# A change to a kernel

A Trainium2 kernel in raw Bass. Each change is traced through the code before it is run; then its result is given, and at the end why.

## The inputs

From the reference program:

~~~python
D_MODEL = 1024
BATCH = 1
SEQ = 512
DEPTH = 1
CHUNK = 64
EPS = 1e-6
ATTN_HEADS = 16
ATTN_KV_HEADS = 4
HEAD_DIM = 64
WINDOW = 128
WINDOW_CHUNKS = WINDOW // CHUNK
ROPE_THETA = 10000.0
Q_W = ATTN_HEADS * HEAD_DIM
KV_W = ATTN_KV_HEADS * HEAD_DIM
SSD_INNER = 2 * D_MODEL
SSD_HEAD_DIM = 64
SSD_HEADS = SSD_INNER // SSD_HEAD_DIM
SSD_GROUPS = 4
SSD_HPG = SSD_HEADS // SSD_GROUPS
SSD_STATE = 128
SSD_CONV = 4
BC_W = SSD_GROUPS * SSD_STATE
SSD_CONV_DIM = SSD_INNER + 2 * BC_W
D_FF = 2816
FFN_CONV = 3
IN_WIDTHS = (Q_W, KV_W, KV_W, SSD_INNER, SSD_CONV_DIM, SSD_HEADS, D_MODEL, D_MODEL)
D_IN = sum(IN_WIDTHS)
kernel_name = "hybrid_swa_sink_ssd_convffn_block"
_drawn_inputs = setup_inputs
def setup_inputs(seed: int = 0) -> dict:
    key = jax.random.key(seed)
    ks = jax.random.split(key, 24)
    nrm = lambda k, shape, scale: jax.random.normal(k, shape, jnp.float32) * scale
    gain = lambda k, n: 1.0 + nrm(k, (DEPTH, n), 0.05)
    dt0 = jnp.exp(jax.random.uniform(ks[6], (DEPTH, SSD_HEADS), jnp.float32,
                                     math.log(1e-3), math.log(1e-1)))
    offsets = jax.random.randint(ks[1], (BATCH, 1), 0, 4096, dtype=jnp.int32)
    return {
        "x": nrm(ks[0], (BATCH, SEQ, D_MODEL), 1.0),
        "positions": offsets + jnp.arange(SEQ, dtype=jnp.int32)[None, :],
        "mix_pre_norm": gain(ks[2], D_MODEL),
        "w_in": nrm(ks[3], (DEPTH, D_MODEL, D_IN), D_MODEL ** -0.5),
        "attn_sinks": nrm(ks[4], (DEPTH, ATTN_HEADS), 0.5),
        "ssd_conv_w": nrm(ks[5], (DEPTH, SSD_CONV, SSD_CONV_DIM), SSD_CONV ** -0.5),
        "ssd_conv_b": nrm(ks[7], (DEPTH, SSD_CONV_DIM), 0.02),
        "ssd_dt_bias": dt0 + jnp.log(-jnp.expm1(-dt0)),
        "ssd_a_log": jnp.log(jax.random.uniform(ks[8], (DEPTH, SSD_HEADS), jnp.float32, 1.0, 16.0)),
        "ssd_d": 1.0 + nrm(ks[9], (DEPTH, SSD_HEADS), 0.05),
        "ssd_norm": gain(ks[10], SSD_INNER),
        "w_attn_out": nrm(ks[11], (DEPTH, Q_W, D_MODEL), Q_W ** -0.5),
        "w_ssd_out": nrm(ks[12], (DEPTH, SSD_INNER, D_MODEL), SSD_INNER ** -0.5),
        "w_out": nrm(ks[13], (DEPTH, D_MODEL, D_MODEL), D_MODEL ** -0.5),
        "mix_post_norm": gain(ks[14], D_MODEL),
        "ffn_pre_norm": gain(ks[15], D_MODEL),
        "w_up": nrm(ks[16], (DEPTH, D_MODEL, 2 * D_FF), D_MODEL ** -0.5),
        "ffn_conv_w": nrm(ks[17], (DEPTH, FFN_CONV, 2 * D_FF), FFN_CONV ** -0.5),
        "ffn_conv_b": nrm(ks[18], (DEPTH, 2 * D_FF), 0.02),
        "w_down": nrm(ks[19], (DEPTH, D_FF, D_MODEL), D_FF ** -0.5),
        "ffn_post_norm": gain(ks[20], D_MODEL),
    }
def setup_inputs(seed=0):
    import zlib
    import numpy as np
    out = dict(_drawn_inputs(seed))
    spreads = {}
    factors = {'attn_sinks': 8.0, 'ffn_conv_b': 3.464}
    for name, (base, spread) in spreads.items():
        noise = np.random.default_rng([zlib.crc32(name.encode()), seed]).standard_normal(out[name].shape)
        drawn = base * np.exp(spread * noise) if base else spread * noise
        out[name] = __import__('jax').numpy.asarray(drawn.astype(out[name].dtype))
    for name, factor in factors.items():
        out[name] = (out[name] * factor).astype(out[name].dtype)
    return out
~~~

## The kernel

This version passes the check below. Parts that the changes do not touch are left out, as marked.

~~~python
from contextlib import ExitStack
import concourse.bass as bass
from concourse import mybir
F32 = mybir.dt.float32
F32R = mybir.dt.float32r
I32 = mybir.dt.int32
ALU = mybir.AluOpType
ACT = mybir.ActivationFunctionType
AX_X = mybir.AxisListType.X
P = 128
EPS = 1e-6
ROPE_THETA = 10000.0
# ... lines 13 to 16 left out
def hybrid_block(nc, x, positions, mix_pre_norm, w_in, attn_sinks, ssd_conv_w, ssd_conv_b, ssd_dt_bias,
                 ssd_a_log, ssd_d, ssd_norm, w_attn_out, w_ssd_out, w_out, mix_post_norm,
                 ffn_pre_norm, w_up, ffn_conv_w, ffn_conv_b, w_down, ffn_post_norm, out):
    S, D = x.shape[1], x.shape[2]
    NT, KD = S // P, D // P
# ... lines 22 to 24 left out
    QW, KW = QH * HD, HD
# ... lines 26 to 39 left out
    FF = w_down.shape[1]
    KF = FF // P
# ... lines 42 to 49 left out
    N_D = N_C2 + 3 * NG
    N_E = N_D + KD // 2
    N_F = N_E + KF
    w_in, w_at, w_so = w_in[0], w_attn_out[0], w_ssd_out[0]
    w_o, w_u, w_d = w_out[0], w_up[0], w_down[0]
    x2, out2 = x[0], out[0]
    ctx = ExitStack()
    with ctx:
        def sb(name, shape, dt=F32, where=ctx):
            return where.enter_context(nc.sbuf_tensor(name, shape, dt))
        def sem(name):
            return ctx.enter_context(nc.semaphore(name))
# ... lines 62 to 66 left out
        oT = sb("oT", [P, KD, S])
        yT = sb("yT", [P, KI, S])
        ident = sb("ident", [P, P])
        par = sb("par", [P, 2, P])
        small = sb("small", [P, 64])
# ... lines 72 to 76 left out
        prow = sb("prow", [P, 3, P], where=gctx)
# ... lines 78 to 92 left out
        rtmp = sb("rtmp", [P, QW + KW], where=gctx)
        va = sb("va", [P, NT + 1, HD], where=gctx)
        qT = sb("qT", [P, 2, S], where=gctx)
        kT = sb("kT", [P, S], where=gctx)
        conv = sb("conv", [P, 6, S], where=gctx)
        tanh_c = sb("tanh_c", [P, 2, S], where=gctx)
        b_tok = sb("b_tok", [P, S], where=gctx)
# ... lines 100 to 121 left out
        def two(v):
            return v.rearrange("p a b -> p (a b)")
        rhi = sb("rhi", [P, KF, S], F32R)
        rlo = sb("rlo", [P, KF, S], F32R)
        gt = sb("gt", [P, 2, S])
# ... lines 127 to 132 stand in the diff
        ps = ctx.enter_context(nc.psum_tensor("ps", [P, 8, 512], F32))
        S_ = {}
        for name in (
            "x_in0", "x_in1", "x_in2", "x_in3", "consts_in", "par_in", "par2_in", "posT_ok", "pool_c", "loaded0", "loaded1", "hi_done", "lo_done", "blk_done",
            "act_chain", "dve_chain", "pool_chain", "xsq", "rstd", "xn", "xT_mm", "u_plain", "uhi_ok", "u_ok", "u2_ok", "yv_zero", "parT_mm", "par_ok",
# ... lines 138 to 144 left out
            "mg_hi", "mg_lo", "mg_lo2", "res_in", "out_mm", "d_sq", "d_rstd", "d_h", "h_sq", "h_rstd", "hn_ok", "hT_mm", "h_plain", "h_hi", "h_ok",
            "up_mm", "ftap", "fconv", "ftanh", "f_ok", "fhi_ok", "flo_ok", "fpar_ok", "dn_mm", "e_sq", "e_rstd", "e_ok", "stored",
# ... lines 147 to 152 left out
        def bank(b, n=512):
            return ps[:, b, 0:n]
        def plain(t):
            return two(work[:, 2 * t:2 * t + 2, :]).rearrange("p (k c) -> p k c", k=KD)
        def tile_done(eng, G, f):
            if f % 2 == 0:
                eng.wait_ge(s["conv_mm"], G * 3 + (f // 2 + 1))
            else:
                eng.wait_ge(s["blk_done"], G * PER_G + (3 + f // 2))
# ... lines 162 to 165 left out
        def _(sp):
            def put(n, pieces):
                if n >= 2:
                    sp.wait_ge(s["lo_done"], n - 1)
                for dst, src in pieces:
                    sp.dma_start(dst, src).then_inc(loaded[n % 2], 64 // len(pieces))
            def rows_of(w, k0, nk, c0, width):
                return w[k0 * P:(k0 + nk) * P, c0:c0 + width].rearrange("(k p) n -> p k n", p=P)
            for t in range(2):
                sp.dma_start(xin[:, t, :], x2[t * P:(t + 1) * P, :]).then_inc(x_in[t], 16)
            for k in range(TAPS):
                sp.dma_start(prow[k * XT:(k + 1) * XT, 0, :], ssd_conv_w[0, k].rearrange("(t c) -> t c", c=P)).then_inc(s["par_in"], 16)
            at = TAPS * XT
            for v in (ssd_conv_b[0], mix_pre_norm[0]):
                n = v.shape[0] // P
                sp.dma_start(prow[at:at + n, 0, :], v.rearrange("(t c) -> t c", c=P)).then_inc(s["par_in"], 16)
                at += n
            sp.dma_start(posi[:, :], positions[0].rearrange("(t c) -> t c", c=P)).then_inc(s["par_in"], 16)
            for t in range(2, NT):
                sp.dma_start(xin[:, t, :], x2[t * P:(t + 1) * P, :]).then_inc(x_in[t], 16)
            def late_parameters():
                rows = ffn_conv_w[0].rearrange("k (t c) -> (k t) c", c=P)
                sp.dma_start(prow[:, 2, :], rows[0:P]).then_inc(s["par2_in"], 16)
                at = 0
                for v in (ssd_norm[0], ffn_pre_norm[0], ffn_conv_b[0]):
                    n = v.shape[0] // P
                    sp.dma_start(prow[at:at + n, 1, :], v.rearrange("(t c) -> t c", c=P)).then_inc(s["par2_in"], 16)
                    at += n
                sp.dma_start(prow[at:at + FTAPS * 2 * KF - P, 1, :], rows[P:]).then_inc(s["par2_in"], 16)
            for g in range(NG):
# ... lines 196 to 204 left out
                if g == 0:
                    for j, v in enumerate((ssd_dt_bias, ssd_a_log, ssd_d)):
                        sp.dma_start(hp[:, j, :], v[0].partition_broadcast(P)).then_inc(s["consts_in"], 16)
                    sp.dma_start(sinks[:, :], attn_sinks[0].partition_broadcast(P)).then_inc(s["consts_in"], 16)
# ... lines 209 to 227 left out
            for b in range(KD // 2):
                put(N_D + b, [(raw[b % 2].rearrange("p (k n) -> p k n", k=2), rows_of(w_o, 2 * b, 2, 0, D))])
                if b == 0:
                    sp.wait_ge(s["split_lo"], KD + KI)
                    sp.dma_start(resid, x2.rearrange("(t p) d -> p t d", p=P)).then_inc(s["res_in"], 16)
                if b == KD // 2 - 1:
                    sp.wait_ge(s["mg_lo"], KD - 2)
                    sp.dma_start(normw[:, 0, :], mix_post_norm[0].partition_broadcast(P)).then_inc(s["res_in"], 16)
                    sp.dma_start(normw[:, 1, :], ffn_post_norm[0].partition_broadcast(P)).then_inc(s["res_in"], 16)
            for j in range(KF):
# ... lines 238 to 247 stand in the diff
            def link(ins):
                chain[0] += 1
                ins.then_inc(s["pool_chain"], 1)
                pool.wait_ge(s["pool_chain"], chain[0])
            for t_, v in ((ident, 0.0), (tri, 1.0), (above_f, 1.0)):
                link(pool.memset(t_[:, :], v))
            link(pool.memset(small[:, 0:1], -0.5))
# ... lines 255 to 258 left out
            pool.affine_select(out=ident[:, :], in_=ident[:, :], compare_op=ALU.not_equal, fill=1.0, base=0,
# ... lines 260 to 264 left out
            def inverse_root(dst, ssum, scale, done):
                pool.tensor_scalar(dst, ssum, scale, EPS, ALU.mult, ALU.add).then_inc(s["pool_c"], 1)
                count[0] += 1
                pool.wait_ge(s["pool_c"], count[0])
                pool.tensor_tensor(dst, dst, small[:, 0:1], ALU.pow).then_inc(s[done], 1)
            count = [HALF + 3]
            def root_x(t):
                pool.wait_ge(s["xsq"], t + 1)
                inverse_root(small[:, 8 + t:9 + t], small[:, 4 + t:5 + t], 1.0 / D, "rstd")
# ... lines 274 to 279 left out
            link(pool.tensor_tensor(r3(w0[:, 0:NA]), small[:, 12:16].unsqueeze(2).to_broadcast([P, NT, HALF]),
                                    inv[:, :].unsqueeze(1).to_broadcast([P, NT, HALF]), ALU.mult))
            link(pool.tensor_scalar(w1[:, 0:NA], w0[:, 0:NA], 1.0 / 6.283185307179586, MAGIC, ALU.mult, ALU.add))
            link(pool.tensor_scalar(w1[:, 0:NA], w1[:, 0:NA], -MAGIC, None, ALU.add))
# ... lines 284 to 293 left out
            pool.tensor_scalar(w0[:, NA:2 * NA], w1[:, NA:2 * NA], -1.0, 1.5707963267948966, ALU.mult, ALU.add).then_inc(s["ang_ok"], 1)
# ... lines 295 to 300 left out
            def group(i, p):
# ... lines 302 to 313 left out
                for t in range(NT):
# ... lines 315 to 330 left out
                    pool.tensor_scalar(small[:, 20:21], small[:, 16:17], 1.0 / (4 * XW), EPS, ALU.mult,
                                       ALU.add).then_inc(s["pool_c"], 1)
                    pool.wait_ge(s["pool_c"], T + (base + 1))
                    pool.wait_ge(s["yn_ok"], T)
                    pool.tensor_tensor(small[:, 17:18], small[:, 20:21], small[:, 0:1], ALU.pow).then_inc(s["yrstd"], 1)
            with pool.Fori(0, NG // 2) as i:
                group(i, 0)
                group(i, 1)
            count[0] = base + NG * NT
# ... lines 340 to 355 stand in the diff
                act.wait_ge(loaded[sl], landed)
                if n_next is not None:
                    act.wait_ge(s["blk_done"], n_next)
                act.activation(whi[sl][:, 0:width] if into is None else into, raw[sl][:, 0:width], ACT.Copy).then_inc(s["hi_done"], 1)
            def square_x(t):
                act.wait_ge(x_in[t], 16)
                act.activation(junk[:, t * D:(t + 1) * D], xin[:, t, :], ACT.Square,
                               accum_out=small[:, 4 + t:5 + t]).then_inc(s["xsq"], 1)
# ... lines 364 to 369 left out
            act.wait_ge(s["parT_mm"], 2)
            NCP = (TAPS + 1) * XT
            act.activation(par[:, 0, NCP:P], ps[:, 7, NCP:P], ACT.Copy).then_inc(s["par_ok"], 1)
            act.activation(par[:, 0, 0:NCP], ps[:, 7, 0:NCP], ACT.Copy, scale=0.5).then_inc(s["par_ok"], 1)
            act.activation(small[:, 12:16], ps[:, 7, P:P + NT], ACT.Copy).then_inc(s["posT_ok"], 1)
# ... lines 375 to 379 left out
            act.wait_ge(s["parT_mm"], 4)
            act.activation(par[:, 1, 0:KI], ps[:, 3, 0:KI], ACT.Copy, scale=0.5).then_inc(s["par_ok"], 1)
            act.activation(par[:, 1, KI:NR1], ps[:, 3, KI:NR1], ACT.Copy).then_inc(s["par_ok"], 1)
            act.activation(fcw[:, :, :].rearrange("p k t -> p (k t)")[:, 0:P], ps[:, 3, NR1:NR1 + P], ACT.Copy).then_inc(s["par_ok"], 1)
# ... lines 384 to 391 left out
            def group(i, p):
# ... lines 393 to 403 left out
                def turn_y(t, first_tile, b):
                    act.activation(yT[:, bass.ds(first_tile, 4), t * P:(t + 1) * P],
                                   bank(b).rearrange("p (f c) -> p f c", f=4), ACT.Copy).then_inc(s["yT_sb"], 1)
                def tok(f):
                    act.wait_ge(s["tok_mm"], G * 5 + (f + 1))
                    if f == 0:
                        act.activation(b_tok[:, :], bank(0), ACT.Copy).then_inc(s["tok_sb"], 1)
# ... lines 411 to 421 left out
                for t in range(NT):
                    if t < NT - 1:
                        act.wait_ge(s["qkv_mm"], G * (NT - 1) + (t + 1))
                    else:
                        act.wait_ge(s["blk_done"], G * PER_G + 2)
# ... lines 427 to 429 left out
                    act.activation(va[0:64, t, :], ps[0:64, t, vc], ACT.Copy).then_inc(s["va_ok"], 1)
                    act.activation(va[64:128, t + 1, :], ps[64:128, t, vc], ACT.Copy).then_inc(s["va_ok"], 1)
                    act.activation(qkv_sb[:, t, :], bank(t, QKV), ACT.Copy).then_inc(s["qkv_sb"], 1)
# ... lines 433 to 457 left out
                act.activation(dec[:, :, :, :].rearrange("p a t h -> p (a t h)"), bank(3, 3 * NT * SH), ACT.Exp).then_inc(s["decay_ok"], 1)
# ... lines 459 to 464 left out
                for t in range(NT):
# ... lines 466 to 487 left out
                    else:
                        act.wait_ge(s["blk_done"], G * PER_G + PER_G)
                    act.wait_ge(s["zg_ok"], T)
                    act.wait_ge(s["wsq"], T)
                    act.activation(tanh_z[:, :], bank(t % 2), ACT.Tanh, scale=0.5).then_inc(s["ztanh"], 1)
# ... lines 493 to 496 left out
                    act.activation(pT[:, :, :].rearrange("p h l -> p (h l)"), bank(4), ACT.Copy).then_inc(s["pT_sb"], 1)
                    act.wait_ge(s["o_mm"], T + 1)
                    act.activation(oT[:, bass.ds(G * 2, 2), t * P:(t + 1) * P],
                                   bank(4, 2 * P).rearrange("p (f c) -> p f c", f=2), ACT.Copy, scale=0.5).then_inc(s["o_sb"], 1)
                    act.wait_ge(s["w_ok"], T + 1)
                    act.activation(tanh_z[:, :], yv[:, :], ACT.Square, accum_out=small[:, 16:17]).then_inc(s["wsq"], 1)
# ... lines 503 to 507 left out
            for k in range(KD):
                act.activation(rhi[:, KD + k, :], oT[:, k, :], ACT.Copy).then_inc(s["split_hi"], 1)
            act.wait_ge(s["yT_mm"], NG * NT + 1)
            act.activation(yT[:, KI - 4:KI, (NT - 1) * P:S], bank(7).rearrange("p (f c) -> p f c", f=4), ACT.Copy).then_inc(s["yT_sb"], 1)
# ... lines 512 to 514 left out
            def gate_a(i, first=False):
# ... lines 516 to 518 left out
                for m in range(2):
                    if m == 0:
                        act.wait_ge(s["ga_mm"], i + 1)
                    else:
                        act.wait_ge(s["blk_done"], n + 1)
                    act.wait_ge(s["at_ok"], i * 2)
                    act.activation(tga[m], bank(m), ACT.Tanh, scale=0.5).then_inc(s["ga_tanh"], 1)
# ... lines 526 to 530 left out
            act.wait_ge(s["blk_done"], N_C2)
            for k in range(KD, KI):
                act.activation(rhi[:, k, :], yT[:, k, :], ACT.Copy, scale=par[:, 1, SN + k:SN + k + 1]).then_inc(s["split_hi"], 1)
            with act.Fori(0, NG // 2) as i:
                for q in range(6):
# ... lines 536 to 538 left out
                    if j == 0:
                        for m in range(2):
                            if m == 0:
                                act.wait_ge(s["gb_mm"], i * 2 + (r + 1))
                            else:
                                act.wait_ge(s["blk_done"], n + 1)
                            act.wait_ge(s["so_ok"], i * 4 + 2 * r)
                            act.activation(tga[m], bank(4 + m), ACT.Tanh, scale=0.5).then_inc(s["gb_tanh"], 1)
            act.wait_ge(s["blk_done"], N_D - 2)
            for k in range(KD):
                act.wait_ge(s["so_ok"], k + 1)
                act.activation(uhi[:, k, :], oT[:, k, :], ACT.Copy).then_inc(s["mg_hi"], 1)
# ... lines 551 to 553 left out
                act.wait_ge(s["h_plain"], t + 1)
                act.activation(uhi[:, :, t * P:(t + 1) * P], plain(t), ACT.Copy).then_inc(s["h_hi"], 1)
            def out_square(t):
                if t < NT - 1:
# ... lines 558 to 568 stand in the diff
                act.activation(two(work[:, 2 * t:2 * t + 2, :]), resid[:, t, :], ACT.Copy,
                               scale=small[:, 36 + t:37 + t]).then_inc(s["hn_ok"], 1)
            for b in range(1, KD // 2):
                hi_of(N_D + b)
            hi(0, 64 * (N_E // 2 + 1), N_D, into=ahead_hi[0])
# ... lines 574 to 589 stand in the diff
                hi(q, 64 * (N_E // 2 + 2), N_E - 1 + q)
            def up(i, first=False):
                for q in range(2):
                    n = i * 2 + (N_E + q)
# ... lines 594 to 596 left out
                    for v in range(2):
                        if v == 0:
                            act.wait_ge(s["up_mm"], J + 1)
                        else:
                            act.wait_ge(s["blk_done"], n + 1)
                        act.activation(work[:, v, :], bank(2 * q + v), ACT.Identity, scale=fpar[:, q, FTAPS - 1, v:v + 1],
                                       bias=fpar[:, q, FTAPS, v:v + 1]).then_inc(s["ftap"], 1)
                    if not first:
                        hi(q, 64 * (i + ((N_E + q + 2) // 2 + 1)), n + 1)
                    act.wait_ge(s["fconv"], J + 1)
                    act.activation(work[:, 2, :], work[:, 0, :], ACT.Tanh).then_inc(s["ftanh"], 1)
                    act.wait_ge(s["f_ok"], J + 1)
                    act.activation(rhi[:, bass.ds(J, 1), :], work[:, 3:4, :], ACT.Copy).then_inc(s["fhi_ok"], 1)
            up(0, True)
            with act.Fori(1, KF // 2) as i:
# ... lines 612 to 624 stand in the diff
            def link(ins):
                links["n"] += 1
                ins.then_inc(s["dve_chain"], 1)
                dve.wait_ge(s["dve_chain"], links["base"] + links["n"])
            def lo(sl, done, width=BLK, h=None, into=None):
                dve.wait_ge(s["hi_done"], done)
# ... lines 631 to 638 left out
            dve.wait_ge(s["par_in"], 16 * 7)
            link(dve.tensor_copy(rtmp[0:NT, 0:P], posi[:, :]))
            def weigh(t, turned, weight, done):
                dve.wait_ge(s[turned], t + 1)
                dve.tensor_tensor(plain(t), two(ps[:, 2 * t:2 * t + 2, :]).rearrange("p (k c) -> p k c", k=KD),
                                  weight.unsqueeze(2).to_broadcast([P, KD, P]), ALU.mult).then_inc(s[done], 1)
            def rest(t, hi_name, done, n=KD):
                dve.wait_ge(s[hi_name], t + 1)
                c = slice(t * P, (t + 1) * P)
                dve.tensor_tensor(ulo[:, 0:n, c], plain(t)[:, 0:n, :], uhi[:, 0:n, c].bitcast(F32), ALU.subtract).then_inc(s[done], 1)
            for t in range(NT + 2):
                if t < NT:
                    dve.wait_ge(s["rstd"], t + 1)
                    dve.tensor_scalar(xin[:, t, :], xin[:, t, :], small[:, 8 + t:9 + t], None, ALU.mult).then_inc(s["xn"], 1)
# ... lines 653 to 671 left out
            def group(i, p):
# ... lines 673 to 686 left out
                def silu(f):
                    dve.wait_ge(s["tanhed"], G * 6 + (f + 1))
                    dve.scalar_tensor_tensor(out=conv[:, f, :], in0=tanh_c[:, f % 2, :], scalar=1.0, in1=conv[:, f, :],
                                             op0=ALU.add, op1=ALU.mult).then_inc(s["silu_ok"], 1)
# ... lines 691 to 723 left out
                link(dve.tensor_scalar(dtw[:, 3, :], dtw[:, 2, :], 2.0, None, ALU.add))
# ... lines 725 to 728 left out
                for d in range(15, 1, -2):
                    link(dve.scalar_tensor_tensor(out=dtw[:, 3, :], in0=dtw[:, 3, :], scalar=1.0 / d, in1=dtw[:, 5, :],
                                                  op0=ALU.add, op1=ALU.mult))
                link(dve.scalar_tensor_tensor(out=dtw[:, 3, :], in0=dtw[:, 3, :], scalar=1.0, in1=dtw[:, 4, :],
                                              op0=ALU.add, op1=ALU.mult))
                link(dve.tensor_scalar(dtw[:, 0, :], dtw[:, 0, :], 0.0, None, ALU.max))
                dts = dt_s[:, :, :].rearrange("p t h -> p (t h)")
                link(dve.scalar_tensor_tensor(out=dts, in0=dtw[:, 3, :], scalar=2.0, in1=dtw[:, 0, :], op0=ALU.mult, op1=ALU.add))
# ... lines 737 to 754 left out
                def norm_y(T):
                    dve.wait_ge(s["yrstd"], T + 1)
                    dve.tensor_scalar(yv[:, :], yv[:, :], small[:, 17:18], 0.5, ALU.mult, ALU.mult).then_inc(s["yn_ok"], 1)
                for t in range(NT):
# ... lines 759 to 766 stand in the diff
                            m = decay_m[:, 4 * q:4 * q + 4, :]
                            dve.tensor_tensor(m, m, cb_m[:, :].unsqueeze(1).to_broadcast([P, 4, P]), ALU.mult).then_inc(s["m_ok"], 1)
                    def times_dt():
                        dve.wait_ge(s["y_mm"], T)
                        if t == 0:
# ... lines 772 to 778 stand in the diff
                    mx = sm[:, 1, :].rearrange("p (a b) -> p a b", a=2)
                    if t == 0:
                        link(dve.memset(sc[0:64, :, :, 64:P], MASKED))
                    link(dve.tensor_reduce(sm[:, 0, :].rearrange("p (a b) -> p a b", a=2), sc, AX_X, ALU.max))
                    link(dve.tensor_tensor(sm[:, 1, :], sm[:, 0, :], sinkg[:, :], ALU.max))
                    dve.wait_ge(s["pT_mm"], T)
                    link(dve.tensor_tensor(pr[:, :, :, 0:P], sc, mx.unsqueeze(3).to_broadcast([P, 2, 2, P]), ALU.subtract))
                    dve.tensor_tensor(probs[:, :, P:P + 1], sinkg[:, :].unsqueeze(2), sm[:, 1, :].unsqueeze(2),
                                      ALU.subtract).then_inc(s["smx"], 1)
# ... lines 788 to 799 stand in the diff
                    dve.scalar_tensor_tensor(out=zg[:, :], in0=tanh_z[:, :], scalar=1.0, in1=bank(t % 2),
                                             op0=ALU.add, op1=ALU.mult).then_inc(s["zg_ok"], 1)
                    dve.wait_ge(s["y_mm"], T + 1)
                    dve.wait_ge(s["xd_ok"], T + 1)
                    if t:
                        link(dve.tensor_tensor(h8(yv[:, :]), h8(bank(6)), heads(dec[:, 1, t, :], SH, HD), ALU.mult))
                        dve.tensor_tensor(yv[:, :], yv[:, :], bank(5), ALU.add).then_inc(s["y_done"], 1)
                        dve.wait_ge(s["y_done"], T + 1)
                        link(dve.tensor_tensor(yv[:, :], yv[:, :], xd[:, :], ALU.add))
                    else:
                        dve.wait_ge(s["yT_mm"], G * NT + 1)
                        dve.tensor_tensor(yv[:, :], bank(6), xd[:, :], ALU.add).then_inc(s["y_done"], 1)
# ... lines 812 to 814 left out
                    if t < NT - 1:
                        dve.wait_ge(s["st_mm"], G * (NT - 1) + (t + 1))
                        if t == 0:
                            dve.tensor_copy(state[:, :], bank(7)).then_inc(s["st_ok"], 1)
                        else:
                            link(dve.tensor_tensor(h8(state[:, :]), h8(state[:, :]), heads(dec[:, 2, t, :], SH, HD), ALU.mult))
                            dve.tensor_tensor(state[:, :], state[:, :], bank(7), ALU.add).then_inc(s["st_ok"], 1)
# ... lines 822 to 829 left out
            for k in range(KD):
                dve.wait_ge(s["split_hi"], k + 1)
                dve.tensor_tensor(rlo[:, KD + k, :], oT[:, k, :], rhi[:, KD + k, :].bitcast(F32), ALU.subtract).then_inc(s["split_lo"], 1)
# ... lines 833 to 838 left out
            def gate_a(i, first=False):
# ... lines 840 to 843 left out
                for m in range(2):
# ... lines 845 to 847 left out
                    else:
                        dve.wait_ge(s["blk_done"], n + 2)
                    dve.scalar_tensor_tensor(out=oT[:, bass.ds(i * 2 + m, 1), :], in0=gt[:, m:m + 1, :], scalar=1.0,
                                             in1=ps[:, 2 + m:3 + m, :], op0=ALU.add, op1=ALU.mult).then_inc(s["at_ok"], 1)
# ... lines 852 to 857 left out
            with dve.Fori(0, NG // 2) as i:
                links["n"], links["base"] = 0, i * 4 + before
                for q in range(6):
# ... lines 861 to 863 left out
                    if j == 2:
                        for m in range(2):
# ... lines 866 to 868 left out
                            else:
                                dve.wait_ge(s["blk_done"], n + 1)
                            link(dve.scalar_tensor_tensor(out=tga[m], in0=tga[m], scalar=1.0, in1=bank(6 + m),
                                                          op0=ALU.add, op1=ALU.mult))
                            o_ = oT[:, bass.ds(i * 4 + (2 * r + m), 1), :]
                            dve.tensor_tensor(o_, o_, gt[:, m:m + 1, :], ALU.add).then_inc(s["so_ok"], 1)
            links["n"], links["base"] = before + 4 * (NG // 2), 0
            for k in range(KD - 2, KD):
                dve.wait_ge(s["mg_hi"], k + 1)
                dve.tensor_tensor(ulo[:, k, :], oT[:, k, :], uhi[:, k, :].bitcast(F32), ALU.subtract).then_inc(s["mg_lo2"], 1)
            for b in range(1, KD // 2):
# ... lines 880 to 903 stand in the diff
            weigh_h(3)
            rest_h(3)
            for q in range(2):
                lo(q, N_E + 3 + q)
            before = links["n"]
            UP_LINKS = 2 * 4
            def up(i, first=False):
                links["n"], links["base"] = 0, i * UP_LINKS + before
                for q in range(2):
                    J = i * 2 + q
                    n = J + N_E
                    for v in range(2):
                        dve.tensor_copy(fpar[:, q, :, v:v + 1], fcw[:, :, bass.ds(J + KF * v, 1)]).then_inc(s["fpar_ok"], 1)
                    for v in range(2):
                        dve.wait_ge(s["ftap"], J * 2 + (v + 1))
                        for k in range(FTAPS - 2, -1, -1):
                            sh = FTAPS - 1 - k
                            ins = dve.scalar_tensor_tensor(out=work[:, v, sh:], in0=ps[:, 2 * q + v, 0:S - sh],
                                                           scalar=fpar[:, q, k, v:v + 1], in1=work[:, v, sh:], op0=ALU.mult, op1=ALU.add)
# ... lines 923 to 927 left out
                    link(dve.scalar_tensor_tensor(out=work[:, 2, :], in0=work[:, 2, :], scalar=1.0, in1=work[:, 0, :],
                                                  op0=ALU.add, op1=ALU.mult))
                    dve.wait_ge(s["flo_ok"], J)
                    dve.tensor_tensor(work[:, 3, :], work[:, 2, :], work[:, 1, :], ALU.mult).then_inc(s["f_ok"], 1)
                    dve.wait_ge(s["fhi_ok"], J + 1)
                    dve.tensor_tensor(rlo[:, bass.ds(J, 1), :], work[:, 3:4, :], rhi[:, bass.ds(J, 1), :].bitcast(F32),
# ... lines 934 to 937 left out
            up(0, True)
            with dve.Fori(1, KF // 2) as i:
                up(i)
# ... lines 941 to 952 stand in the diff
                return w.rearrange("p (k n) -> p k n", k=k)
            def features(b, sl, m, acts, first=True, last=True, span=slice(0, S), split=None):
                hi_, lo_ = (tiles(w, KD) for w in split or (whi[sl][:, :], wlo[sl][:, :]))
                for k in range(KD):
                    ah, al = acts(k)
                    c = slice(m * P, (m + 1) * P)
                    pe.matmul(bank(b)[:, span], hi_[:, k, c], ah[:, span], start=first and k == 0, stop=False)
                    pe.matmul(bank(b)[:, span], hi_[:, k, c], al[:, span], start=False, stop=False)
                    ins = pe.matmul(bank(b)[:, span], lo_[:, k, c], ah[:, span], start=False, stop=last and k == KD - 1)
# ... lines 962 to 967 left out
                return uhi[:, k, :], ulo[:, k, :]
            def turn_tile(t, src, done):
                for k in range(KD):
# ... lines 971 to 987 stand in the diff
            pe.transpose(ps[:, 3, NR1:NR1 + P], prow[:, 2, :], ident[:, :]).then_inc(s["parT_mm"], 1)
            def turn_y(b):
                for f in range(4):
                    ins = pe.transpose(ps[:, b, f * P:(f + 1) * P], yv[:, f * P:(f + 1) * P], ident[:, :])
                ins.then_inc(s["yT_mm"], 1)
            def group(i, p):
# ... lines 994 to 999 left out
                for h in range(2):
                    sl = block_ready(h)
                    wh, wl = (w[sl][:, 0:4 * QKV].rearrange("p (k n) -> p k n", k=4) for w in (whi, wlo))
                    for t in range(NT):
# ... lines 1004 to 1009 left out
                        for k in range(4):
                            ins = tokens(bank(t, QKV), uhi[:, 4 * h + k, c], ulo[:, 4 * h + k, c], wh[:, k, :], wl[:, k, :],
                                         h == 0 and k == 0, h == 1 and k == 3)
                        if t == NT - 1:
                            ins.then_inc(s["blk_done"], 1)
                        elif h == 1:
# ... lines 1016 to 1020 left out
                def conv_tiles(j):
                    sl = block_ready(j)
                    for m in range(2):
# ... lines 1024 to 1032 left out
                        features(4 + f % 4, sl, m, u).then_inc(s["conv_mm"] if m == 0 else s["blk_done"], 1)
# ... lines 1034 to 1061 left out
                for t in range(NT):
# ... lines 1063 to 1070 left out
                    for q in range(2):
# ... lines 1072 to 1074 left out
                        pe.matmul(bank(2 + q), above[:, :], seg_lo[:, q, :], start=False, stop=True).then_inc(s["seg_mm"], 1)
# ... lines 1076 to 1080 left out
                    pe.matmul(bank(6, P), conv[:, 0, c], conv[:, 1, c], start=True, stop=True).then_inc(s["cb_mm"], 1)
# ... lines 1082 to 1100 left out
                    def z_tile(halves=range(2)):
# ... lines 1102 to 1108 left out
                        for h in halves:
# ... lines 1110 to 1114 left out
                            if t == NT - 1:
                                ins.then_inc(s["blk_done"], 1)
# ... lines 1117 to 1143 left out
                    if t < NT - 1:
# ... lines 1145 to 1149 left out
                        pe.matmul(bank(7), b_tok[:, c], xdtd[:, :], start=True, stop=True).then_inc(s["st_mm"], 1)
# ... lines 1151 to 1166 left out
            def gate_a(i, first=False):
# ... lines 1168 to 1171 left out
                features(1, 0, 1, u).then_inc(s["blk_done"], 1)
# ... lines 1173 to 1183 left out
                features(3, 1, 1, o).then_inc(s["blk_done"], 1)
# ... lines 1185 to 1190 left out
            with pe.Fori(0, NG // 2) as i:
                for q in range(6):
                    r, j = divmod(q, 3)
                    pe.wait_ge(s["lo_done"], i * 6 + (N_C2 + q + 1))
                    if j == 0:
                        pe.wait_ge(s["gb_tanh"], i * 4 + 2 * r)
                        features(4, q % 2, 0, u).then_inc(s["gb_mm"], 1)
                        features(5, q % 2, 1, u).then_inc(s["blk_done"], 1)
                    elif j == 1:
# ... lines 1200 to 1202 left out
                        features(7, q % 2, 1, y, True, False).then_inc(s["blk_done"], 1)
                    else:
                        pe.wait_ge(s["split_lo"], KD + KI)
                        y = lambda k: (rhi[:, KD + k, :], rlo[:, KD + k, :])
# ... lines 1207 to 1216 stand in the diff
                                     wh[:, k, 512 * h:512 * h + 512], wl[:, k, 512 * h:512 * h + 512],
                                     b == 0 and k == 0, b == n - 1 and k == 1)
                    return ins
                def ready(b):
                    pe.wait_ge(s["lo_done"], n0 + b + 1)
# ... lines 1222 to 1241 stand in the diff
            order = range(NT)
            def turn_h(t):
                pe.wait_ge(s["hn_ok"], t + 1)
                turn_tile(t, two(work[:, 2 * t:2 * t + 2, :]), "hT_mm")
# ... lines 1246 to 1252 stand in the diff
            all_tokens(KD // 2, N_D, uhi, ulo, merged_ok, bank_ok, "out_mm", between)
            half = slice(0, S // 2), slice(S // 2, S)
            for q in range(2):
                pe.wait_ge(s["lo_done"], N_E + q + 1)
# ... lines 1257 to 1264 stand in the diff
                features(2 * q + 1, q, 1, u, span=half[1], split=(ahead_hi[q], ahead_lo[q])).then_inc(s["blk_done"], 1)
            def up(i):
                for q in range(2):
                    J = i * 2 + q
                    pe.wait_ge(s["lo_done"], J + (N_E + 1))
                    pe.wait_ge(s["f_ok"], J - 1)
                    features(2 * q, q, 0, u).then_inc(s["up_mm"], 1)
                    features(2 * q + 1, q, 1, u).then_inc(s["blk_done"], 1)
            with pe.Fori(1, KF // 2) as i:
                up(i)
            order = (3, 2, 0, 1)
            def bank_ok(b):
                if b < 4:
                    pe.wait_ge(s["f_ok"], KF - 1 + b // 2)
            all_tokens(KF // 2, N_F, rhi, rlo, lambda k: pe.wait_ge(s["flo_ok"], k), bank_ok, "dn_mm")
# ... lines 1280 to 1302 left out
~~~

## The check

Each version is built for the chip and then run in the instruction-level simulator with its race detector on. The run must end, and the outputs must be finite and agree with the reference within bounds. A version can fail by a data race, a semaphore race, a deadlock, NaN or inf, wrong values, a read of memory that it has not written, or a refusal by the build. The simulator fills memory that was never written with NaN and refuses most reads of bytes that still belong to an earlier tile.

## Change 1, to the kernel above

~~~diff
--- before.py
+++ after.py
@@ -127,6 +127,7 @@
         tga = [gt[:, m, :] for m in range(2)]
         resid = xin
         work = yT[:, 8:16, :]
+        squares = [two(oT[:, 4 + 2 * j:6 + 2 * j, :]) for j in range(2)]
         ahead_hi = [two(rhi[:, KF - 8 + 4 * q:KF - 4 + 4 * q, :]) for q in range(2)]
         ahead_lo = [two(rlo[:, KF - 8 + 4 * q:KF - 4 + 4 * q, :]) for q in range(2)]
         normw = oT[:, 0:4, :].rearrange("p a b -> p (a b)").rearrange("p (w d) -> p w d", w=2)
@@ -238,10 +239,13 @@
                 put(N_E + j, [(wide(j % 2)[:, :, h * P:(h + 1) * P], rows_of(w_u, 0, KD, FF * h + P * j, P)) for h in range(2)])
             for b in range(KF // 2):
                 put(N_F + b, [(raw[b % 2].rearrange("p (k n) -> p k n", k=2), rows_of(w_d, 2 * b, 2, 0, D))])
-            for t in range(NT):
+            for t in range(NT - 1):
                 sp.wait_ge(s["e_ok"], t + 1)
-                sp.dma_start(out2[t * P:(t + 1) * P, :], work[:, 2 * t:2 * t + 2, :].rearrange("p a b -> p (a b)")).then_inc(s["stored"], 16)
-            sp.wait_ge(s["stored"], 16 * NT)
+                sp.dma_start(out2[t * P:(t + 1) * P, :], two(work[:, 2 * t:2 * t + 2, :])).then_inc(s["stored"], 16)
+            for h in range(2):
+                sp.wait_ge(s["e_ok"], NT + h)
+                sp.dma_start(out2[S - P:S, 512 * h:512 * h + 512], work[:, 2 * NT - 2 + h, :]).then_inc(s["stored"], 16)
+            sp.wait_ge(s["stored"], 16 * (NT + 1))
         @block.gpsimd
         def _(pool):
             chain = [0]
@@ -340,16 +344,22 @@
             for k in range(KD - 2):
                 pool.wait_ge(s["mg_hi"], k + 1)
                 pool.tensor_tensor(ulo[:, k, :], oT[:, k, :], uhi[:, k, :].bitcast(F32), ALU.subtract).then_inc(s["mg_lo"], 1)
-            for a in (0, 2):
-                for t in (a, a + 1):
+            for name, t in (("d", 0), ("d", 1), ("h", 0), ("h", 1), ("d", 2), ("h", 2), ("d", 3), ("h", 3)):
+                if name == "d":
                     pool.wait_ge(s["d_sq"], t + 1)
                     inverse_root(small[:, 28 + t:29 + t], small[:, 24 + t:25 + t], 1.0 / D, "d_rstd")
-                for t in (a, a + 1):
+                else:
                     pool.wait_ge(s["h_sq"], t + 1)
                     inverse_root(small[:, 36 + t:37 + t], small[:, 32 + t:33 + t], 1.0 / D, "h_rstd")
-            for t in range(NT):
+            for t in range(NT - 1):
                 pool.wait_ge(s["e_sq"], t + 1)
-                inverse_root(small[:, 44 + t:45 + t], small[:, 40 + t:41 + t], 1.0 / D, "e_rstd")
+                inverse_root(small[:, 48 + t:49 + t], small[:, 40 + t:41 + t], 1.0 / D, "e_rstd")
+            c = 48 + NT - 1
+            pool.wait_ge(s["e_sq"], NT)
+            link(pool.tensor_scalar(small[:, c:c + 1], small[:, 39 + NT:40 + NT], 1.0 / D, EPS, ALU.mult, ALU.add))
+            pool.wait_ge(s["e_sq"], NT + 1)
+            link(pool.tensor_scalar(small[:, c:c + 1], small[:, 40 + NT:41 + NT], 1.0 / D, small[:, c:c + 1], ALU.mult, ALU.add))
+            pool.tensor_tensor(small[:, c:c + 1], small[:, c:c + 1], small[:, 0:1], ALU.pow).then_inc(s["e_rstd"], 1)
         @block.scalar
         def _(act):
             def hi(sl, landed, n_next, width=BLK, into=None):
@@ -558,11 +568,15 @@
                     act.wait_ge(s["out_mm"], t + 1)
                 else:
                     act.wait_ge(s["blk_done"], N_E)
-                act.activation(two(work[:, 2 * t:2 * t + 2, :]), two(ps[:, 2 * t:2 * t + 2, :]), ACT.Square,
+                if t:
+                    act.wait_ge(s["d_sq"], t)
+                act.activation(squares[0], two(ps[:, 2 * t:2 * t + 2, :]), ACT.Square,
                                accum_out=small[:, 24 + t:25 + t]).then_inc(s["d_sq"], 1)
             def h_square(t):
                 act.wait_ge(s["d_h"], t + 1)
-                act.activation(two(work[:, 2 * t:2 * t + 2, :]), resid[:, t, :], ACT.Square,
+                if t:
+                    act.wait_ge(s["h_sq"], t)
+                act.activation(squares[1], resid[:, t, :], ACT.Square,
                                accum_out=small[:, 32 + t:33 + t]).then_inc(s["h_sq"], 1)
             def h_norm(t):
                 act.wait_ge(s["h_rstd"], t + 1)
@@ -574,16 +588,18 @@
             out_square(0)
             hi(1, 64 * (N_E // 2 + 1), N_D, into=ahead_hi[1])
             out_square(1)
-            for t in range(2):
-                h_square(t)
-                h_norm(t)
+            h_square(0)
+            h_norm(0)
+            h_square(1)
             out_square(2)
+            h_norm(1)
             h_hi(0)
+            h_square(2)
             h_hi(1)
             out_square(3)
-            for t in range(2, NT):
-                h_square(t)
-                h_norm(t)
+            h_norm(2)
+            h_square(3)
+            h_norm(3)
             h_hi(2)
             h_hi(3)
             for q in range(2):
@@ -612,13 +628,19 @@
                 up(i)
             for b in range(2, KF // 2):
                 hi_of(N_F + b)
-            for t in range(NT):
-                if t < NT - 1:
-                    act.wait_ge(s["dn_mm"], t + 1)
+            for t in range(NT - 1):
+                act.wait_ge(s["dn_mm"], t + 1)
+                if t:
+                    act.wait_ge(s["e_sq"], t)
+                act.activation(squares[0], two(ps[:, 2 * t:2 * t + 2, :]), ACT.Square,
+                               accum_out=small[:, 40 + t:41 + t]).then_inc(s["e_sq"], 1)
+            for h in range(2):
+                if h == 0:
+                    act.wait_ge(s["dn_mm"], NT)
                 else:
                     act.wait_ge(s["blk_done"], N_F + KF // 2)
-                act.activation(two(work[:, 2 * t:2 * t + 2, :]), two(ps[:, 2 * t:2 * t + 2, :]), ACT.Square,
-                               accum_out=small[:, 40 + t:41 + t]).then_inc(s["e_sq"], 1)
+                act.activation(squares[1][:, 512 * h:512 * h + 512], bank(2 * NT - 2 + h), ACT.Square,
+                               accum_out=small[:, 39 + NT + h:40 + NT + h]).then_inc(s["e_sq"], 1)
         @block.vector
         def _(dve):
             links = {"n": 0, "base": 0}
@@ -759,8 +781,8 @@
                     T = G * NT + t
                     dve.wait_ge(s["cb_mm"], T + 1)
                     dve.tensor_tensor(cb_m[:, :], bank(6, P), tri[:, :], ALU.mult).then_inc(s["cbm_ok"], 1)
-                    def mask_decays():
-                        for q in range(2):
+                    def mask_decays(quads):
+                        for q in quads:
                             dve.wait_ge(s["lexp"], T * 2 + (q + 1))
                             if q == 0:
                                 dve.wait_ge(s["cbm_ok"], T + 1)
@@ -772,7 +794,8 @@
                             dve.wait_ge(s["tok_sb"], G * 5 + 5)
                         dve.tensor_tensor(h8(xdt[:, :]), h8(x_tok[:, t, :]), heads(dt_s[:, t, :], SH, HD), ALU.mult).then_inc(s["xdt_ok"], 1)
                     if t == 0:
-                        mask_decays()
+                        mask_decays(range(2))
+                        times_dt()
                     dve.wait_ge(s["s_mm"], T + 1)
                     sc = ps[:, 4:6, 0:2 * P].rearrange("p a (b k) -> p a b k", b=2)
                     pr = probs[:, :, :].rearrange("p (a b) k -> p a b k", a=2)
@@ -788,12 +811,14 @@
                     if t:
                         norm_y(T - 1)
                     if t:
-                        mask_decays()
-                    times_dt()
+                        mask_decays((0,))
                     dve.wait_ge(s["sexp"], T + 1)
                     link(dve.tensor_reduce(sm[:, 2, :], probs[:, :, :], AX_X, ALU.add))
                     link(dve.reciprocal(sm[:, 3, :], sm[:, 2, :]))
                     dve.tensor_tensor(probs[:, :, 0:P], probs[:, :, 0:P], heads(sm[:, 3, :], QH, P), ALU.mult).then_inc(s["p_ok"], 1)
+                    if t:
+                        mask_decays((1,))
+                        times_dt()
                     if t == NT - 1:
                         lo_next(6, BLK if p else 4 * QKV)
                     dve.wait_ge(s["ztanh"], T + 1)
@@ -880,24 +905,28 @@
                 lo((N_D + b) % 2, N_D + b + 1)
             lo(0, N_E + 1, h=ahead_hi[0], into=ahead_lo[0])
             dve.wait_ge(s["res_in"], 48)
+            def out_weighted(t):
+                dve.wait_ge(s["d_sq"], t + 1)
+                link(dve.tensor_tensor(two(work[:, 2 * t:2 * t + 2, :]), two(ps[:, 2 * t:2 * t + 2, :]), normw[:, 0, :], ALU.mult))
             def residual(t):
                 dve.wait_ge(s["d_rstd"], t + 1)
-                wt = two(work[:, 2 * t:2 * t + 2, :])
-                link(dve.scalar_tensor_tensor(out=wt, in0=two(ps[:, 2 * t:2 * t + 2, :]), scalar=small[:, 28 + t:29 + t],
-                                              in1=normw[:, 0, :], op0=ALU.mult, op1=ALU.mult))
-                dve.tensor_tensor(resid[:, t, :], resid[:, t, :], wt, ALU.add).then_inc(s["d_h"], 1)
+                dve.scalar_tensor_tensor(out=resid[:, t, :], in0=two(work[:, 2 * t:2 * t + 2, :]), scalar=small[:, 28 + t:29 + t],
+                                         in1=resid[:, t, :], op0=ALU.mult, op1=ALU.add).then_inc(s["d_h"], 1)
             def weigh_h(t):
                 weigh(t, "hT_mm", par[:, 1, KI:KI + KD], "h_plain")
             def rest_h(t):
                 rest(t, "h_hi", "h_ok")
-            residual(0)
-            residual(1)
+            for t in range(2):
+                out_weighted(t)
+                residual(t)
             lo(1, N_E + 2, h=ahead_hi[1], into=ahead_lo[1])
+            out_weighted(2)
             weigh_h(0)
+            residual(2)
             weigh_h(1)
             rest_h(0)
             rest_h(1)
-            residual(2)
+            out_weighted(3)
             residual(3)
             weigh_h(2)
             rest_h(2)
@@ -941,12 +970,21 @@
             links["n"], links["base"] = before + UP_LINKS * (KF // 2), 0
             for b in range(2, KF // 2):
                 lo((N_F + b) % 2, N_F + b + 1)
-            for t in range(NT):
+            for t in range(NT - 1):
+                wt = two(work[:, 2 * t:2 * t + 2, :])
+                dve.wait_ge(s["e_sq"], t + 1)
+                link(dve.tensor_tensor(wt, two(ps[:, 2 * t:2 * t + 2, :]), normw[:, 1, :], ALU.mult))
                 dve.wait_ge(s["e_rstd"], t + 1)
-                wt = two(work[:, 2 * t:2 * t + 2, :])
-                link(dve.scalar_tensor_tensor(out=wt, in0=two(ps[:, 2 * t:2 * t + 2, :]), scalar=small[:, 44 + t:45 + t],
-                                              in1=normw[:, 1, :], op0=ALU.mult, op1=ALU.mult))
-                dve.tensor_tensor(wt, wt, resid[:, t, :], ALU.add).then_inc(s["e_ok"], 1)
+                dve.scalar_tensor_tensor(out=wt, in0=wt, scalar=small[:, 48 + t:49 + t], in1=resid[:, t, :],
+                                         op0=ALU.mult, op1=ALU.add).then_inc(s["e_ok"], 1)
+            t = NT - 1
+            for h in range(2):
+                dve.wait_ge(s["e_sq"], NT + h)
+                link(dve.tensor_tensor(work[:, 2 * t + h, :], bank(2 * t + h), normw[:, 1, 512 * h:512 * h + 512], ALU.mult))
+            dve.wait_ge(s["e_rstd"], NT)
+            for h in range(2):
+                dve.scalar_tensor_tensor(out=work[:, 2 * t + h, :], in0=work[:, 2 * t + h, :], scalar=small[:, 48 + t:49 + t],
+                                         in1=resid[:, t, 512 * h:512 * h + 512], op0=ALU.mult, op1=ALU.add).then_inc(s["e_ok"], 1)
         @block.tensor
         def _(pe):
             def tiles(w, k):
@@ -971,17 +1009,16 @@
                     ins = pe.transpose(ps[:, 2 * t + k // 4, (k % 4) * P:(k % 4 + 1) * P], src[:, k * P:(k + 1) * P], ident[:, :])
                 ins.then_inc(s[done], 1)
             pe.wait_ge(s["pool_c"], HALF + 1)
+            pe.wait_ge(s["par_in"], 16 * 7)
+            pe.transpose(ps[:, 7, 0:P], prow[:, 0, :], ident[:, :]).then_inc(s["parT_mm"], 1)
+            pe.wait_ge(s["dve_chain"], 3)
+            pe.transpose(ps[:, 7, P:P + NT], rtmp[0:NT, 0:P], ident[0:NT, 0:NT]).then_inc(s["parT_mm"], 1)
             for t in range(NT):
                 pe.wait_ge(s["xn"], t + 1)
                 if t == NT - 1:
                     pe.wait_ge(s["par_ok"], 2)
                     pe.wait_ge(s["posT_ok"], 1)
                 turn_tile(t, xin[:, t, :], "xT_mm")
-                if t == 0:
-                    pe.wait_ge(s["par_in"], 16 * 7)
-                    pe.transpose(ps[:, 7, 0:P], prow[:, 0, :], ident[:, :]).then_inc(s["parT_mm"], 1)
-                    pe.wait_ge(s["dve_chain"], 3)
-                    pe.transpose(ps[:, 7, P:P + NT], rtmp[0:NT, 0:P], ident[0:NT, 0:NT]).then_inc(s["parT_mm"], 1)
             pe.wait_ge(s["par2_in"], 16 * 5)
             pe.wait_ge(s["u_plain"], 2)
             pe.transpose(ps[:, 3, 0:NR1], prow[0:NR1, 1, :], ident[0:NR1, 0:NR1]).then_inc(s["parT_mm"], 1)
@@ -1207,10 +1244,10 @@
                         features(6, q % 2, 0, y, False, True).then_inc(s["so_mm"], 1)
                         features(7, q % 2, 1, y, False, True).then_inc(s["blk_done"], 1)
             def all_tokens(n, n0, acts_hi, acts_lo, tile_ok, bank_ok, done, between=lambda t, b: None):
-                def part(b, k, t):
+                def part(b, k, t, halves=range(2)):
                     wh, wl = tiles(whi[b % 2][:, :], 2), tiles(wlo[b % 2][:, :], 2)
                     c = slice(t * P, (t + 1) * P)
-                    for h in range(2):
+                    for h in halves:
                         if b == 0 and k == 0:
                             bank_ok(2 * t + h)
                         ins = tokens(bank(2 * t + h), acts_hi[:, 2 * b + k, c], acts_lo[:, 2 * b + k, c],
@@ -1222,20 +1259,27 @@
                     tile_ok(2 * b + 2)
                 for b in range(n - 2):
                     ready(b)
-                    for k in range(2):
-                        for t in order:
+                    for t in order:
+                        for k in range(2):
                             ins = part(b, k, t)
                     ins.then_inc(s["blk_done"], 1)
-                for t, b in ((0, n - 2), (1, n - 2), (0, n - 1), (1, n - 1), (2, n - 2), (2, n - 1), (3, n - 2), (3, n - 1)):
+                for t, b in ((0, n - 2), (1, n - 2), (0, n - 1), (1, n - 1), (2, n - 2), (2, n - 1)):
                     if t == 0:
                         ready(b)
                     for k in range(2):
                         ins = part(b, k, t)
-                    if t == NT - 1:
-                        ins.then_inc(s["blk_done"], 1)
-                    elif b == n - 1:
+                    if b == n - 1:
                         ins.then_inc(s[done], 1)
                     between(t, b)
+                for h in range(2):
+                    for b in (n - 2, n - 1):
+                        for k in range(2):
+                            ins = part(b, k, NT - 1, (h,))
+                        if h == 1:
+                            ins.then_inc(s["blk_done"], 1)
+                    if h == 0:
+                        ins.then_inc(s[done], 1)
+                        between(NT - 1, n - 1)
             def bank_ok(b):
                 if b >= 6:
                     pe.wait_ge(s["so_ok"], KD)
@@ -1246,7 +1290,7 @@
             def between(t, b):
                 if (t, b) == (NT - 2, KD // 2 - 1):
                     turn_h(0)
-                if (t, b) == (NT - 1, KD // 2 - 2):
+                if (t, b) == (NT - 1, KD // 2 - 1):
                     turn_h(1)
             def merged_ok(k):
                 pe.wait_ge(s["mg_lo"] if k <= KD - 2 else s["mg_lo2"], k if k <= KD - 2 else k - (KD - 2))
@@ -1257,8 +1301,8 @@
                 pe.wait_ge(s["h_ok"], NT // 2)
                 for m in range(2):
                     features(2 * q + m, q, m, u, span=half[0], split=(ahead_hi[q], ahead_lo[q]))
-                    if m != q:
-                        turn_h(NT // 2 + q)
+                    if q == 0:
+                        turn_h(NT // 2 + m)
             for q in range(2):
                 pe.wait_ge(s["h_ok"], NT)
                 features(2 * q, q, 0, u, span=half[1], split=(ahead_hi[q], ahead_lo[q])).then_inc(s["up_mm"], 1)
~~~

### Trace

1. The diff in order.
   - `squares`: two 1024-wide views, `oT[4:6]` and `oT[6:8]`.
   - SP: three full stores, then two half stores of tile 3; `e_ok`, `stored`.
   - Pool: order of d/h roots; e roots go to `small` 48..51; the last sum is in two parts.
   - ACT: squares go to `squares`; d/h order changes; the last e square is split over banks 6 and 7.
   - DVE: `mask_decays(quads)`, `times_dt` placement, `out_weighted`/`residual`, and the e tail.
   - PE: the parameter transposes move first; `all_tokens` loops t before k; tile 3 goes by halves; `turn_h` moves.

2. Does anyone still need `oT[4:8]` at `out_square(0)`? Its wait is `out_mm` ≥ 1, raised after tile 0's part of block 3. `ready(3)` calls `tile_ok(8)`, so `mg_lo2` ≥ 2; block 2 required `mg_lo` ≥ 6. Every Pool and DVE subtraction that reads `oT` is therefore complete, and the `mg_hi` copies fed those. `normw` lies in `oT[0:4]`, disjoint. ACT rewrites of `squares[0]` wait for `d_sq` ≥ t, and those of `squares[1]` for `h_sq` ≥ t. Closed.

3. Who owns `work` now? `out_weighted(t)` writes `work[2t:2t+2]` after `d_sq` ≥ t+1, so PE is finished with banks 2t and 2t+1 and so is ACT's read. `link` orders this write before `residual(t)`, which reads it and raises `d_h`. `h_norm` overwrites it after `h_rstd`, which follows `h_sq` and `d_h`. `turn_h(t)` overwrites the banks after `hn_ok`, which lies behind the same chain. No open read remains.

4. Can the d/h phase lock?
   - PE: `out_mm` 1, 2, 3, turn 0, tile 3 half 0, turn 1, half 1, then `blk_done` N_E.
   - ACT: out0, hi, out1, hs0, hn0, hs1, out2, hn1, hh0, hs2, hh1, out3, hn2, hs3, hn3.
   - Pool: d0 d1 h0 h1 d2 h2 d3 h3.
   - DVE: ow0 r0 ow1 r1, lo, ow2, weigh0, r2, weigh1, rest0, rest1, ow3, r3.

   Turn 0 needs hn0, which needs d0, d1 and h0; all follow from `out_mm` 2. Turn 1 needs hn1, behind out2, whose `out_mm` 3 was raised before turn 0. hh0 needs weigh0, behind ow2 (`d_sq` 3) and turn 0. hs2 needs r2, which needs d2; Pool reaches d2 after h1, already fed by hs1. hh1 needs weigh1 and turn 1. out3 needs N_E, which PE reaches after turn 1. r3 needs d3 after h2, fed by hs2. No cycle.

5. The first up features: q=0 waits for `h_ok` ≥ 2, so weigh0 and weigh1 have left banks 0..3. After m=0 comes turn 2 (`hn_ok` 3), after m=1 turn 3 (`hn_ok` 4). hn3 needs hs3, which needs r3, and none of these waits for `up_mm`. Turn 3 writes banks 6 and 7 after ow3 read them. Closes.

6. `all_tokens` counts: n-2 blocks raise `blk_done` once each, after all four tiles and both k. Tile 3 runs h=0 over b=n-2 and n-1, then `done`; h=1 then raises `blk_done` twice, the first after the last reader of block n-2. Total n. `done` rises for tiles 0, 1, 2 and half 0, so 4. Start flags fire at b=0, k=0 for each bank, and each half is its own bank, so no `first_mm` clears another open group. `ready(b)` already covers both k, so swapping the loops is harmless. For the down product, order (3,2,0,1) still calls `bank_ok` at the first k of each bank.

7. The tail. ACT squares tiles 0..2 into columns 40, 41, 42; half 0 waits for `dn_mm` ≥ 4, reads bank 6, column 43; half 1 waits for `blk_done`, reads bank 7, column 44. `e_sq` ends at 5. The old reciprocal column 44 would collide; roots are now 48..51, inside the 64 columns. PE works on bank 7 while ACT reads bank 6. DVE reads bank 6 after `e_sq` 4 and bank 7 after 5. By the Trainium skill's PSUM page two engines must not meet on one bank and quadrant; these do not.

8. Pool for the last root: column 51 = s43/D + EPS, linked; then s44/D + column 51, linked; then pow. The sum is right. `link` waits for `chain[0]`; whether the left-out `group` calls `link` in the Fori is not printed, while its printed work counts by `pool_c` and T. SBUF operands, legal for Pool. `e_rstd` totals 4, as DVE waits.

9. `e_ok`: 3, then 4 and 5; SP waits 1, 2, 3, 4, 5, and stores half h after its own increment. `stored` is 80 = 16·5. DVE's in-place update waits for `e_rstd`, and its link waits cover its own writes.

10. The SSD loop. For t>0, DVE does quad 0, then `sexp`, `p_ok`, quad 1, `times_dt`. Could `p_ok` now need quad 1 first? It needs `sexp`, behind `smx`, already raised. The m_ok and `xdt_ok` totals and order per T are unchanged (2 and 1). Quad 1 reads `cb_m` after quad 0's `cbm_ok` wait, with no rewrite of `cb_m` until the next T.

11. At t=0 `times_dt` runs before `s_mm`. It waits for `y_mm` ≥ T and `tok_sb` ≥ G·5+5. Overwriting `xdt` also needs Pool finished with tile T-1; the Pool lines are left out, but DVE has waited for `xd_ok` of T-1, and the state product is formed only for t<3. ACT defines `tok` ahead of the tile loop; its calls are not printed, and no printed line makes them need `smx` or `p_ok`.

12. The head of PE: `par_in` 112 comes from SP alone; `dve_chain` 3 comes from the `rtmp` link ahead of the `xn` loop. Neither needs `xT_mm`. `ident` is covered by `pool_c` ≥ HALF+1. Tile 3, which rewrites bank 7, still waits for `par_ok` 2 and `posT_ok` 1. Closed.

13. Weighing: the riskiest new access is ACT's write into `oT[4:6]`, closed by `tile_ok(2 * b + 2)` ahead of `out_mm`; next is the early `times_dt`, partly behind left-out lines. The printed lines show no fault, so the forecast is a pass.

Verdict before the run: it passes the check (chance of passing: 86 in 100).

### Result

The version passed the check.

## Why change 1 passed

A near version failed with a data race:

~~~text
PsumBankConflict: PSUM bank conflict (core 0): Activation READ(ps) and the earlier DVE READ(ps) both use PSUM bank 0, partitions 0-31, and nothing orders them: the earlier instruction is DVE instruction #688 and engine Activation is only synchronized with DVE instructions through #686.
Prior Instruction I-3203 : DVE TensorTensor wait:S[out_mm]>=1 out=[dt.float32@yT_set+4096:[[8192, 128], [1, 1024]]] in=[dt.float32@ps_set:[[4096, 128], [1, 1024]], dt.float32@oT_set:[[4096, 128], [1, 1024]]] op=AluOpType.mult  update:S[dve_chain]++1
[cut]
~~~

From that version to this one (the hunks that bear on the fault; 2 others are left out):

~~~diff
--- before.py
+++ after.py
@@ -569,9 +569,13 @@
                 else:
                     act.wait_ge(s["blk_done"], N_E)
-                act.activation(squares, two(ps[:, 2 * t:2 * t + 2, :]), ACT.Square,
+                if t:
+                    act.wait_ge(s["d_sq"], t)
+                act.activation(squares[0], two(ps[:, 2 * t:2 * t + 2, :]), ACT.Square,
                                accum_out=small[:, 24 + t:25 + t]).then_inc(s["d_sq"], 1)
             def h_square(t):
                 act.wait_ge(s["d_h"], t + 1)
-                act.activation(squares, resid[:, t, :], ACT.Square,
+                if t:
+                    act.wait_ge(s["h_sq"], t)
+                act.activation(squares[1], resid[:, t, :], ACT.Square,
                                accum_out=small[:, 32 + t:33 + t]).then_inc(s["h_sq"], 1)
             def h_norm(t):
@@ -627,5 +631,7 @@
             for t in range(NT - 1):
                 act.wait_ge(s["dn_mm"], t + 1)
-                act.activation(squares, two(ps[:, 2 * t:2 * t + 2, :]), ACT.Square,
+                if t:
+                    act.wait_ge(s["e_sq"], t)
+                act.activation(squares[0], two(ps[:, 2 * t:2 * t + 2, :]), ACT.Square,
                                accum_out=small[:, 40 + t:41 + t]).then_inc(s["e_sq"], 1)
             for h in range(2):
@@ -901,8 +907,5 @@
             dve.wait_ge(s["res_in"], 48)
             def out_weighted(t):
-                if t < NT - 1:
-                    dve.wait_ge(s["out_mm"], t + 1)
-                else:
-                    dve.wait_ge(s["blk_done"], N_E)
+                dve.wait_ge(s["d_sq"], t + 1)
                 link(dve.tensor_tensor(two(work[:, 2 * t:2 * t + 2, :]), two(ps[:, 2 * t:2 * t + 2, :]), normw[:, 0, :], ALU.mult))
             def residual(t):
@@ -970,5 +973,5 @@
             for t in range(NT - 1):
                 wt = two(work[:, 2 * t:2 * t + 2, :])
-                dve.wait_ge(s["dn_mm"], t + 1)
+                dve.wait_ge(s["e_sq"], t + 1)
                 link(dve.tensor_tensor(wt, two(ps[:, 2 * t:2 * t + 2, :]), normw[:, 1, :], ALU.mult))
                 dve.wait_ge(s["e_rstd"], t + 1)
@@ -977,8 +980,5 @@
             t = NT - 1
             for h in range(2):
-                if h == 0:
-                    dve.wait_ge(s["dn_mm"], NT)
-                else:
-                    dve.wait_ge(s["blk_done"], N_F + KF // 2)
+                dve.wait_ge(s["e_sq"], NT + h)
                 link(dve.tensor_tensor(work[:, 2 * t + h, :], bank(2 * t + h), normw[:, 1, 512 * h:512 * h + 512], ALU.mult))
             dve.wait_ge(s["e_rstd"], NT)
~~~

The riskiest place is the bank that ACT squares and DVE weighs. `out_square(t)` and `out_weighted(t)` both read banks 2t and 2t+1, and both need the same product. What keeps them apart in this version is `dve.wait_ge(s["d_sq"], t + 1)`, which ACT's square raises on completion; the tail does the same with `e_sq` at t + 1 and `NT + h`.

The near version let DVE start on `out_mm` instead. Its message names a DVE TensorTensor waiting for `S[out_mm]>=1`, reading `ps` and `oT` (`normw`), and an Activation READ(ps) of bank 0, partitions 0-31, with nothing ordering them. That Activation is likely `out_square(0)`. Both accesses are reads. The deciding rule is in the message and in the Trainium skill's PSUM page: two engines may not be on one bank and quadrant at once, reads against reads included.

The near version also had one shared `squares` buffer and no `d_sq`, `h_sq` or `e_sq` waits on ACT. Its message does not speak of those; whether they were faults there is not run.

In the kernel before the change, DVE's read of the bank waited for `d_rstd`, which follows `d_sq`, so the square was already finished.

On a chip. No chip run of this version is shown, and a pass in the simulator leaves that open.

The trace in hindsight. The forecast was right. Step 3 decided it: `out_weighted(t)` waits for `d_sq` ≥ t+1, so ACT's read is over; step 7 closes the tail with `e_sq` 4 and 5.

Step 11's "the state product is formed only for t<3" is true, but the printed `st_mm` product reads `xdtd`; for which tiles Pool makes `xdtd` from `xdt` stands in left-out lines. Step 8 left open whether the left-out `group` calls `link`, and step 11 rested on left-out Pool and `tok` lines. The pass settles both for the simulator: no stall and no race was reported there.

To carry over. When a change lets a second engine read a PSUM bank earlier, check that its wait is on the other reader's completion, not only on the matmul's, since two reads of one bank and quadrant also collide.
